# A change to a kernel

A Trainium2 kernel in Tile. Each change is traced through the code before it is run; then its result is given, and at the end why.

## The inputs

From the reference program:

~~~python
D_MODEL = 1024
BATCH = 1
SEQ = 512
DEPTH = 2
NUM_META = 16
MIX_WIDTH = D_MODEL
ATTN_HEADS = D_MODEL // 256
QK_NOPE_DIM = 128
QK_ROPE_DIM = 64
V_HEAD_DIM = 128
Q_LORA_RANK = 3 * D_MODEL // 8
KV_LORA_RANK = D_MODEL // 4
ATTN_WIDTH = ATTN_HEADS * V_HEAD_DIM
ATTN_SCALE = 1.0 / math.sqrt(QK_NOPE_DIM + QK_ROPE_DIM)
ROPE_THETA = 10000.0
Q_BLOCK = 128
SSM_WIDTH = MIX_WIDTH - ATTN_WIDTH
SSM_GROUP = 16
SSM_GROUPS = SSM_WIDTH // SSM_GROUP
SSM_STATE = 64
SSM_CHUNK = 128
DT_MIN = 0.001
DT_MAX = 0.1
IN_WIDTH = Q_LORA_RANK + KV_LORA_RANK + QK_ROPE_DIM + SSM_WIDTH
FFN_HIDDEN = -(-8 * D_MODEL // (3 * 256)) * 256
RMS_EPS = 1e-6
kernel_name = "hymba_mla_s5_hybrid_block"
~~~

The reference program's inputs, by name, type and shape:

~~~text
x: float32 [1, 512, 1024]
meta_tokens: float32 [16, 1024]
norm_mix_g: float32 [2, 1024]
w_in: float32 [2, 1024, 1216]
q_norm_g: float32 [2, 384]
w_uq: float32 [2, 384, 768]
kv_norm_g: float32 [2, 256]
w_ukv: float32 [2, 256, 1024]
ssm_a_re: float32 [2, 32, 64]
ssm_a_im: float32 [2, 32, 64]
ssm_log_dt: float32 [2, 32]
ssm_b_re: float32 [2, 32, 64, 16]
ssm_b_im: float32 [2, 32, 64, 16]
ssm_c_re: float32 [2, 32, 16, 64]
ssm_c_im: float32 [2, 32, 16, 64]
ssm_d: float32 [2, 512]
w_glu: float32 [2, 512, 512]
attn_out_g: float32 [2, 512]
ssm_out_g: float32 [2, 512]
w_o: float32 [2, 1024, 1024]
norm_ffn_g: float32 [2, 1024]
w_gate: float32 [2, 1024, 2816]
w_up: float32 [2, 1024, 2816]
w_down: float32 [2, 2816, 1024]
final_norm_g: float32 [1024]
~~~

## The kernel

This version passes the check below. Parts that the changes do not touch are left out, as marked.

~~~python
import math
from contextlib import ExitStack
import numpy as np
import concourse.bass as bass
import concourse.tile as tile
from concourse import mybir
from concourse._compat import with_exitstack
F32 = mybir.dt.float32
F32R = mybir.dt.float32r
BF16 = mybir.dt.bfloat16
I32 = mybir.dt.int32
AF = mybir.ActivationFunctionType
# ... lines 13 to 15 left out
SEQ = 512
DEPTH = 2
NM = 16
L = SEQ + NM
HALF = L // 2
NH = 4
# ... lines 22 to 37 stand in the diff
for _n, _k in (("mix", 8), ("q", 3), ("kv", 2), ("attn", 4), ("ssm", 4), ("ffn", 8), ("d", 4)):
    GAIN[_n] = (_c, _k)
    _c += _k
GAINS_L = _c
GAINS = GAINS_L * DEPTH + 8
@with_exitstack
def trunk(ctx: ExitStack, tc: tile.TileContext, A, out, dbg=None):
    nc = tc.nc
# ... lines 46 to 63 stand in the diff
        return ps.tile([128, 2, 512], F32, tag="acc", name=name)
    def halves(ap):
        return ap.rearrange("p (a b) -> p a b", a=2)
    def pv(p):
        return p[:, :, 0:HALF]
    def dump(name, ap):
        if name in dbg:
            nc.sync.dma_start(dbg[name], ap)
    def tt(e, o, a, b, op):
        e.tensor_tensor(out=o, in0=a, in1=b, op=op)
    def mul(e, o, a, b):
        tt(e, o, a, b, ALU.mult)
    h = []
    for k in range(8):
        t = cp.tile([128, L], F32, name=f"h{k}")
        nc.sync.dma_start(t, A["hT"][:, k, :])
        h.append(t)
    cst = cp.tile([128, 386], F32, name="cst")
    nc.scalar.dma_start(cst, A["cst"])
    gains = cp.tile([128, GAINS], F32, name="gains")
    nc.scalar.dma_start(gains, A["gains"])
    ident, ones = cst[:, 0:128], cst[:, 128:256]
    sneg, spos = cst[:, 384:385], cst[:, 385:386]
    rope = cp.tile([128, 2 * L], F32, name="rope")
# ... lines 88 to 93 left out
    def gain(l, n, k):
        c, _ = GAIN[n]
        c += l * GAINS_L + k
        return gains[:, c:c + 1]
    def wload(src, lo_on=V):
        n = src.shape[-1]
        raw = wp.tile([128, WC], F32, tag="raw", name="raw", bufs=3)
        nc.sync.dma_start(raw[:, :n], src)
        hi = wp.tile([128, WC], F32R, tag="whi", name="whi")
        lo = wp.tile([128, WC], F32R, tag="wlo", name="wlo")
        S.copy(hi[:, :n], raw[:, :n])
        tt(lo_on, lo[:, :n], raw[:, :n], hi[:, :n].bitcast(F32), ALU.subtract)
        return hi, lo
# ... lines 107 to 115 left out
    def linear(xs, src, evac, lo_on=V, ms=None):
        K = len(xs)
        per = src.shape[-1] // (K * 128)
        late = None
        for c in range(src.shape[0]) if ms is None else ms:
            w = wload(src[c], lo_on)
            for i in range(per):
                acc = acc2()
                product(acc, w, i * K * 128, xs)
                if late is not None:
                    evac(*late)
                late = c * per + i, acc
                yield
        evac(*late)
        yield
    def run(g):
        for _ in g:
            pass
    def split(dst, src, scale=None):
        hi, lo = dst
        if scale is None:
            S.copy(hi, src)
            tt(V, lo, src, hi.bitcast(F32), ALU.subtract)
        else:
# ... lines 140 to 154 stand in the diff
        V.tensor_scalar(out=y.bitcast(I32), in0=t.bitcast(I32), scalar1=-1, scalar2=0x5F3759DF, op0=ALU.mult, op1=ALU.add)
        for _ in range(3):
            mul(V, t, y, y)
# ... lines 158 to 165 stand in the diff
        S.activation(halves(row), acc[0:1, :, 0:HALF], AF.Copy, scale=1.0 / n, bias=eps)
        w = np_.tile([NC, 3 * CT], F32, tag="nw", name="nw", bufs=2)
        m, y, t = (w[:, i * CT:(i + 1) * CT] for i in range(3))
        nc.sync.dma_start(m, row)
        rsqrt(y, t, m)
# ... lines 171 to 177 stand in the diff
            nc.sync.dma_start(cols[:, 1:5], d[:, 16:L].rearrange("a (i p) -> p (a i)", p=128))
        return r
# ... lines 180 to 189 stand in the diff
        def rnd(o, x, c):
            E.tensor_scalar(out=o, in0=x, scalar1=c, scalar2=MAGIC, op0=ALU.mult, op1=ALU.add)
            E.tensor_scalar(out=o, in0=o, scalar1=-MAGIC, scalar2=None, op0=ALU.add)
        def stt(o, a, s, b, op0, op1):
            E.scalar_tensor_tensor(out=o, in0=a, scalar=s, in1=b, op0=op0, op1=op1)
        def exp(o, x):
            n, r, s = small("n"), small("r"), small("s")
            xc = small("xc")
            E.tensor_scalar(out=xc, in0=x, scalar1=-87.0, scalar2=88.0, op0=ALU.max, op1=ALU.min)
            rnd(n, xc, 1.4426950408889634)
            stt(r, n, -0.693359375, xc, ALU.mult, ALU.add)
            stt(r, n, 2.12194440e-4, r, ALU.mult, ALU.add)
# ... lines 202 to 208 stand in the diff
            stt(o, s, 1.0, e.bitcast(F32), ALU.add, ALU.mult)
        dt, mag, x, th = small("dt"), small("mag"), small("x"), small("th")
        exp(dt, ldt)
        yield
        mul(E, x, lr, dt)
        exp(mag, x)
        yield
        mul(E, th, li, dt)
        k, r, z, s, c = (small(n) for n in ("k", "r", "z", "s", "c"))
        rnd(k, th, 2.0 / math.pi)
# ... lines 219 to 230 left out
        yield
        m, am, b = small("m"), small("am"), small("b")
        rnd(m, k, 0.25)
        stt(m, m, -4.0, k, ALU.mult, ALU.add)
        stt(am, m, -1.0, m, ALU.mult, ALU.max)
        E.tensor_scalar(out=b, in0=am, scalar1=-1.0, scalar2=2.0, op0=ALU.mult, op1=ALU.add)
        mul(E, b, b, m)
        E.tensor_scalar(out=am, in0=am, scalar1=-1.0, scalar2=1.0, op0=ALU.mult, op1=ALU.add)
        cs, sn, t = small("cs"), small("sn"), small("t")
        mul(E, cs, am, c)
        mul(E, t, b, s)
        tt(E, cs, cs, t, ALU.subtract)
        mul(E, sn, am, s)
# ... lines 244 to 256 stand in the diff
            t1 = tq[:, 0:n]
            dr, di, ar, ai = re[:, d:d + n], im[:, d:d + n], re[:, a0:a0 + n], im[:, a0:a0 + n]
            mul(E, dr, ar, br)
            mul(E, t1, ai, bi)
            tt(E, dr, dr, t1, ALU.subtract)
            mul(E, di, ar, bi)
            mul(E, t1, ai, br)
            tt(E, di, di, t1, ALU.add)
        cmul(pr, pi, 2, 1, 1, pr[:, 1], pi[:, 1])
        cmul(pr, pi, 3, 2, 1, pr[:, 2], pi[:, 2])
        cmul(pr, pi, 5, 4, 1, pr[:, 4], pi[:, 4])
        yield
        nr, den, u = small("nr"), small("den"), small("u")
        CR, CI = small("CR"), small("CI")
        ni = pi[:, 1]
        E.tensor_scalar(out=nr, in0=pr[:, 1], scalar1=-1.0, scalar2=None, op0=ALU.add)
        mul(E, den, lr, lr)
        mul(E, u, li, li)
        tt(E, den, den, u, ALU.add)
        V.reciprocal(out=den, in_=den)
        mul(E, CR, nr, lr)
        mul(E, u, ni, li)
        tt(E, CR, CR, u, ALU.add)
        mul(E, CR, CR, den)
        mul(E, CI, ni, lr)
# ... lines 282 to 293 stand in the diff
            S.activation(pir[:, j], pi[:, 7 - j], AF.Copy, scale=sneg)
        S.activation(pr, pr, AF.Copy, scale=spos)
        S.activation(pi, pi, AF.Copy, scale=-1.0)
        yield
        mag8 = cp.tile([128, NL], F32, tag="mag8", name="mag8", bufs=DEPTH)
        mul(E, mag8, mag, mag)
        mul(E, mag8, mag8, mag8)
        mul(E, mag8, mag8, mag8)
        def square(dr, di, ar, ai):
            q = small("q")
            mul(E, q, ai, ai)
            mul(E, dr, ar, ar)
            tt(E, dr, dr, q, ALU.subtract)
            stt(di, ar, 2.0, ai, ALU.mult, ALU.mult)
        def power2(a, n):
            for i in range(n):
                b2 = small("e0"), small("e1")
# ... lines 311 to 318 stand in the diff
        E.tensor_scalar(out=a[1], in0=a[1], scalar1=sneg, scalar2=None, op0=ALU.mult)
        for x, n in ((lo, 3), (hi, 4)):
            E.memset(x[0][:, 0], 1.0)
# ... lines 322 to 330 left out
            yield
        prm["mag8", l] = mag8
        prm.update(prr=prr, pir=pir, CR=CRk, CIn=CIn, CIp=CIp, prs=pr, pim=pi, lo=lo, hi=hi)
    def prep_tables(l, q, ea, eb):
        gs = slice(q * 8, q * 8 + 8)
        def big(ap, ax, n):
            return ap[:, :, gs].rearrange("p t g -> p g t").unsqueeze(ax).to_broadcast([128, 8, 9, 8])
        hi = [big(x, 3, 9) for x in prm["hi"]]
        lo = [big(x, 2, 8) for x in prm["lo"]]
# ... lines 340 to 346 stand in the diff
            nc.sync.dma_start(dst[:, x * 8 * TW:(x + 1) * 8 * TW], t)
            yield
        mats["tab", l, q] = dst
# ... lines 350 to 356 stand in the diff
            return ap[:, gs].unsqueeze(2).to_broadcast([128, 4, HC])
        bb1, bb2, t = (raw[:, i * 64:(i + 1) * 64].rearrange("p (g h) -> p g h", g=4) for i in (4, 5, 6))
        for o, x, y, ci in ((bb1, b1, b2, "CIn"), (bb2, b2, b1, "CIp")):
            mul(ea, o, x, bh(prm["CR"]))
            mul(ea, t, y, bh(prm[ci]))
            tt(ea, o, o, t, ALU.add)
        yield
        def power(E, dst, tmp, x1, x2, p1, p2, n):
            def bt(ap):
                return ap.unsqueeze(2).to_broadcast([128, 4, n, HC])
            def bp(ap):
                return ap[:, :, gs].rearrange("p t g -> p g t").unsqueeze(3).to_broadcast([128, 4, n, HC])
            mul(E, dst, bt(x1), bp(p1))
# ... lines 370 to 387 stand in the diff
        mats["c8", l, u] = dst
# ... lines 389 to 395 stand in the diff
        mats["k", l, u] = dst
        yield
    def prep(l, ea, eb):
        yield from prep_small(l)
        for q in range(4):
            yield from prep_quarter(l, q, ea, eb)
    def prep_quarter(l, q, ea, eb):
        yield from prep_tables(l, q, ea, eb)
        for u in range(2):
            yield from prep_mats(l, q * 2 + u, ea, eb)
# ... lines 406 to 412 stand in the diff
                split((x[:, 0], x[:, 1]), h[k], gain(self.l, self.n, k))
                self.xs.append(x)
            self.sq.add(h[k])
        def R(self):
# ... lines 417 to 511 stand in the diff
                S.copy(sw[b * 32:(b + 1) * 32], src[(b ^ 1) * 32:((b ^ 1) + 1) * 32])
            mul(V, src, src, rcos)
            mul(V, sw, sw, rsin)
            tt(V, src, src, sw, ALU.add)
            split((dst[:, 0], dst[:, 1]), src)
        ud = [dp.tile([CT, 128, NC], F32, name=f"ud{l}_{q}") for q in range(4)]
# ... lines 518 to 529 stand in the diff
            tt(V, halves(t), pv(acc), halves(R()), ALU.mult)
            if m == 6:
                rope_to(kr, t)
                return
            if m < 6:
                i, xs2, sq, g = m - 4, ckv, sqkv, "kv"
            else:
# ... lines 537 to 588 stand in the diff
            Pw, off = wide("P"), 0
            for i in range(5):
                n, w = (16 if i == 0 else 128), ends[i]
                acc = acc2("sc")
                spans = [(0, 0, max(256, w))] if i < 4 else [(0, 0, HALF), (1, HALF, HALF)]
                qs = slice(tt0[i], tt0[i] + 128)
                for a, s0, sn in spans:
                    o, ks = acc[:, a, 0:sn], slice(s0, s0 + sn)
                    for j, (qi, ki) in enumerate(((0, 0), (0, 1), (1, 0))):
                        T.matmul(o, qn[hd][:, qi, qs], kn[hd][:, ki, ks], start=j == 0, stop=False)
                        T.matmul(o, qr[hd // 2][rows, qi, qs], kr[rows, ki, ks], start=False,
                                 stop=j == 2 and i == 4 and a == 0)
                dg = acc[:, 0, 0:16] if i == 0 else acc[:, 0, w - 128:w] if i < 4 else acc[:, 1, 136:264]
                mw = 16 if i == 0 else 128
                T.matmul(dg, identb, maskb[:, 0:mw], start=False, stop=True)
                sv = acc[0:n, 0, 0:w] if i < 4 else acc[0:n, :, 0:HALF]
                Pi = Pw[:, off:off + w]
                off += w
                po = Pi[0:n, 0:w] if i < 4 else halves(Pi)[0:n]
                st3 = np_.tile([128, 4], F32, tag="st", name="st")
                V.tensor_reduce(out=st3[0:n, 0:1], in_=sv, axis=AX.X if i < 4 else AX.XY, op=ALU.max)
                V.tensor_scalar(out=st3[0:n, 1:2], in0=st3[0:n, 0:1], scalar1=-SCALE, scalar2=None, op0=ALU.mult)
                S.activation(po, sv, AF.Exp, bias=st3[0:n, 1:2], scale=SCALE, accum_out=st3[0:n, 2:3])
                V.reciprocal(out=st3[0:n, 3:4], in_=st3[0:n, 2:3])
                V.tensor_scalar(out=Pi[0:n, 0:w], in0=Pi[0:n, 0:w], scalar1=st3[0:n, 3:4], scalar2=None, op0=ALU.mult)
                Ps.append(Pi)
                yield
        def values(hd, Ps):
            tiles = [pair("PT") for _ in range(4)]
            PT = [tiles[0], tiles[1], tiles[2], tiles[3], tiles[3]]
# ... lines 619 to 621 left out
            for j in range(5):
                sn, s0 = (16 if j == 0 else 128), tt0[j]
                pt = acc2("ptr")
                for i in range(j, 5):
                    n = 16 if i == 0 else 128
                    o = pt[0:sn, 1, 256:272] if i == 0 else pt[0:sn, (i - 1) // 2, ((i - 1) % 2) * 128:((i - 1) % 2) * 128 + 128]
                    T.transpose(o, Ps[i][0:n, s0:s0 + sn], ident[0:n, 0:n])
                x = PT[j]
                def part(c0, c1, src):
                    n = src.shape[0]
                    v = (lambda ap: ap) if len(src.shape) == 2 else halves
                    split((v(x[0:n, 0, c0:c1]), v(x[0:n, 1, c0:c1])), src)
                if j < 2:
                    part(0, 512, pt[0:sn, :, 0:256])
                    if j == 0:
                        part(512, 528, pt[0:sn, 1, 256:272])
# ... lines 638 to 644 left out
                yield
            acc = acc2("pvo")
            for a in range(2):
                js = range(3) if a == 0 else range(5)
                for j in js:
                    sn = 16 if j == 0 else 128
# ... lines 651 to 688 stand in the diff
            if not Ra:
                Ra.append(rnorm(sqa.acc, 512))
            t = single("wo")
            tt(V, halves(t), pv(acc), halves(Ra[0]), ALU.mult)
            tt(P, h[m], h[m], t, ALU.add)
        Rs = []
        def ev_ssm(m, acc):
            if not Rs:
                Rs.append(rnorm(sqs.acc, 512, 16 * EPS))
            t = single("wo")
            tt(V, halves(t), pv(acc), halves(Rs[0]), ALU.mult)
            hv = h[m].rearrange("p (c j) -> p j c", j=CT)
# ... lines 701 to 709 stand in the diff
        R2 = []
        def ev_up(i, ga, ua, hid):
            if not R2:
                R2.append(single("R2"))
                S.activation(R2[0], nf.R(), AF.Copy, scale=0.5)
            gt = wide("g")
            g, th = gt[:, 0:L], gt[:, L:2 * L]
            tt(V, halves(g), pv(ga), halves(nf.R()), ALU.mult)
            S.activation(th, g, AF.Tanh, scale=0.5)
            V.scalar_tensor_tensor(out=g, in0=th, scalar=1.0, in1=g, op0=ALU.add, op1=ALU.mult)
            tt(V, halves(th), pv(ua), halves(R2[0]), ALU.mult)
            mul(V, g, g, th)
# ... lines 722 to 727 stand in the diff
            last = t0 + ph == NHT
            for i in range(t0, t0 + ph):
# ... lines 730 to 735 stand in the diff
                ev_up(i, ga, ua, hid)
                step(nxt, 2)
            for m in range(8):
                w = wload(A["w_down"][l, m][:, t0 * 128:(t0 + ph) * 128])
                acc = acc2("da")
                product(acc, w, 0, hid)
                tt(V, halves(h[m]), pv(acc), halves(h[m]), ALU.add)
                if last:
# ... lines 744 to 749 stand in the diff
    for k in range(8):
        norms_in[0].add(k)
    for l in range(DEPTH):
        layer(l, norms_in[l], norms_in[l + 1], prep(l + 1, P, P) if l + 1 < DEPTH else iter(()))
    sq = norms_in[DEPTH].sq
    acc = acc2("nacc")
    for a in range(2):
        T.matmul(acc[:, a, 0:HALF], ones, sq.acc[:, a * HALF:(a + 1) * HALF], start=True, stop=True)
    m, y, t = single("fm"), single("fy"), single("ft")
    V.tensor_scalar(out=halves(m), in0=pv(acc), scalar1=1.0 / D, scalar2=EPS, op0=ALU.mult, op1=ALU.add)
    rsqrt(y, t, m)
    for k in range(8):
        o = single("o")
        V.scalar_tensor_tensor(out=o, in0=h[k], scalar=gains[:, GAINS_L * DEPTH + k:GAINS_L * DEPTH + k + 1], in1=y,
                               op0=ALU.mult, op1=ALU.mult)
        nc.sync.dma_start(out[:, k, :], o[:, NM:])
def _tiles(w, per):
    l, k, m = w.shape
    k, m = k // 128, m // 128
    w = w.reshape(l, k, 128, m // per, per, 128).transpose(0, 3, 2, 4, 1, 5)
    return np.ascontiguousarray(w).reshape(l, m // per, 128, per * k * 128)
def _constants():
    cst = np.zeros((128, 386), np.float32)
    cst[:, 0:128] = np.eye(128)
    cst[:, 128:256] = 1.0
    cst[:, 256:384] = np.where(np.arange(128)[None, :] <= np.arange(128)[:, None], 0.0, -1e30)
    cst[:, 384] = np.where(np.arange(128) < 64, -1.0, 1.0)
    cst[:, 385] = -cst[:, 384]
    inv = (1.0 / (np.float32(10000.0) ** (np.arange(0, 64, 2, dtype=np.float32) / np.float32(64)))).astype(np.float32)
    ang = np.arange(L, dtype=np.float32)[:, None] * inv[None, :]
    c, s = np.cos(ang).T, np.sin(ang).T
    rope = np.concatenate([np.concatenate([c, c, c, c]), np.concatenate([-s, s, -s, s])], axis=1).astype(np.float32)
    return cst, np.ascontiguousarray(rope)
def _layout(i):
    perm = np.arange(512).reshape(4, 8, 16).transpose(0, 2, 1).reshape(-1)
    a = {}
    h0 = np.concatenate([i["meta_tokens"], i["x"][0]], axis=0)
    a["hT"] = np.ascontiguousarray(h0.T.reshape(8, 128, L).transpose(1, 0, 2))
    w = i["w_in"]
    kr = w[:, :, 640:704]
# ... lines 790 to 801 stand in the diff
    a["w_gate"] = _tiles(i["w_gate"], 1)
    a["w_up"] = _tiles(i["w_up"], 1)
    a["w_down"] = _tiles(i["w_down"], 1)
    def col(v, k):
        return v.reshape(k, 128).T
    g = []
    for l in range(DEPTH):
        g += [col(i["norm_mix_g"][l], 8), col(i["q_norm_g"][l], 3), col(i["kv_norm_g"][l], 2), col(i["attn_out_g"][l], 4),
              col(i["ssm_out_g"][l][perm], 4), col(i["norm_ffn_g"][l], 8), col(i["ssm_d"][l][perm], 4)]
    g.append(col(i["final_norm_g"], 8))
    a["gains"] = np.concatenate(g, axis=1)
    re, im = (np.concatenate([x, x], axis=2).transpose(0, 2, 1) for x in (i["ssm_a_re"], i["ssm_a_im"]))
    dt = np.broadcast_to(i["ssm_log_dt"][:, None, :], (DEPTH, 128, G))
    a["ssmp"] = np.concatenate([re, im, dt], axis=2)
    def gph(x):
        return x.transpose(0, 2, 1, 3).reshape(DEPTH, 64, 8, 64).transpose(0, 2, 1, 3)
    br, bi = gph(i["ssm_b_re"]), gph(i["ssm_b_im"])
    cr, ci = gph(i["ssm_c_re"].transpose(0, 1, 3, 2)), gph(i["ssm_c_im"].transpose(0, 1, 3, 2))
    top = np.concatenate([br, bi, cr, ci], axis=3)
    bot = np.concatenate([bi, br, ci, cr], axis=3)
    a["ssmbc"] = np.concatenate([top, bot], axis=2)
    a["cst"], a["rope"] = _constants()
    return {k: np.ascontiguousarray(v) for k, v in a.items()}
def build(arrays, debug=()):
    import concourse.bacc as bacc
    nc = bacc.Bacc("TRN2", target_bir_lowering=False, num_devices=1)
    A = {k: nc.dram_tensor(k, v.shape, mybir.dt.from_np(v.dtype), kind="ExternalInput").ap() for k, v in arrays.items()}
# ... lines 829 to 840 left out
~~~

## The check

Each version is built for the chip and then run in the instruction-level simulator with its race detector on. The run must end, and the outputs must be finite and agree with the reference within bounds. A version can fail by a data race, a semaphore race, a deadlock, NaN or inf, wrong values, a read of memory that it has not written, or a refusal by the build. The simulator fills memory that was never written with NaN and refuses most reads of bytes that still belong to an earlier tile. Tile gives a tile its slot at its first write; tiles of one tag take their slots in the order in which the code first writes them, while other ready work may be reordered; a deadlock over slots is found when the kernel is built.

## Change 1, to the kernel above

~~~diff
--- before.py
+++ after.py
@@ -22,16 +22,18 @@
 G = 32
 HC = 16
 CT = 8
+PAIRS = 16
+SINGLES = 7
 NC = L // CT
 FFN = 2816
 NHT = FFN // 128
 EPS = 1e-6
 SCALE = 1.0 / math.sqrt(192.0)
 FFN_PHASES = (8, 7, 7)
-WEAVE = ((2, 2, 1), (1, 1, 1))
+WEAVE = ((7, 2, 1), (1, 1, 1))
 MAGIC = 12582912.0
 WC = 1024
-SW = 576
+SW = 528
 TW = 72
 GAIN = {}
 _c = 0
@@ -46,18 +48,25 @@
     dbg = dbg or {}
     def pool(name, bufs=1, **kw):
         return ctx.enter_context(tc.tile_pool(name=name, bufs=bufs, **kw))
-    cp, wp, pp, gp = pool("cp"), pool("wp", 2), pool("pp", 21), pool("gp", 4)
-    sp, qp, tp, np_ = pool("sp", 6), pool("qp", 11), pool("tp", 18), pool("np", 12)
+    cp, wp, pp = pool("cp"), pool("wp", 2), pool("pp", PAIRS)
+    sp, vp, np_ = pool("sp", SINGLES), pool("vp", 6), pool("np", 8)
     ps, ps1 = pool("ps", 3, space=bass.MemoryType.PSUM), pool("ps1", 2, space=bass.MemoryType.PSUM)
     dp = pool("dp", space=bass.MemoryType.DRAM)
     V, S, P, T = nc.vector, nc.scalar, nc.gpsimd, nc.tensor
     def pair(name):
         return pp.tile([128, 2, L], F32R, tag="pair", name=name)
-    def single(name, w=L, p=sp):
-        t = p.tile([128, SW], F32, tag="single", name=name)
-        return t[:, :w]
-    def side(name, w=L):
-        return single(name, w, qp)
+    def single(name):
+        return sp.tile([128, L], F32, tag="single", name=name)
+    scope = {}
+    def enter(n):
+        leave()
+        scope["cm"] = tc.tile_pool(name=f"{n}{len(mats)}", bufs=1)
+        scope["p"] = scope["cm"].__enter__()
+    def leave():
+        if "cm" in scope:
+            scope.pop("cm").__exit__(None, None, None)
+    def side(tag, w, bufs, name=None, dt=F32):
+        return scope["p"].tile([128, w], dt, tag=tag, name=name or tag, bufs=bufs)
     def wide(name):
         return sp.tile([128, 1360], F32, tag="wide", name=name, bufs=2)
     def acc2(name="acc"):
@@ -140,15 +149,14 @@
             S.activation(hi, src, AF.Copy, scale=scale)
             V.scalar_tensor_tensor(out=lo, in0=src, scalar=scale, in1=hi.bitcast(F32), op0=ALU.mult, op1=ALU.subtract)
     class Squares:
-        def __init__(self, name, get=single, on=V):
-            self.acc, self.name, self.get, self.on = None, name, get, on
-        def add(self, src):
+        def __init__(self, on=V):
+            self.acc, self.on = None, on
+        def add(self, src, spare=False):
+            t = src if spare else single("sq")
+            S.activation(t, src, AF.Square)
             if self.acc is None:
-                self.acc = self.get(self.name)
-                S.activation(self.acc, src, AF.Square)
+                self.acc = t
             else:
-                t = self.get(self.name + "t")
-                S.activation(t, src, AF.Square)
                 tt(self.on, self.acc, self.acc, t, ALU.add)
     def rsqrt(y, t, m):
         V.tensor_single_scalar(out=t.bitcast(I32), in_=m.bitcast(I32), scalar=1, op=ALU.logical_shift_right)
@@ -158,8 +166,8 @@
             V.scalar_tensor_tensor(out=t, in0=t, scalar=-0.5, in1=m, op0=ALU.mult, op1=ALU.mult)
             V.scalar_tensor_tensor(out=y, in0=t, scalar=1.5, in1=y, op0=ALU.add, op1=ALU.mult)
     norms = [0]
-    def rnorm(sq, n, eps=EPS, get=single, cols=None):
-        row = single("row")[0:1]
+    def rnorm(sq, n, eps=EPS, cols=None):
+        row = np_.tile([1, L], F32, tag="row", name="row", bufs=1)
         acc = acc2("nacc")
         for a in range(2):
             T.matmul(acc[0:1, a, 0:HALF], ones[:, 0:1], sq[:, a * HALF:(a + 1) * HALF], start=True, stop=True)
@@ -171,7 +179,7 @@
         d = dp.tile([1, L], F32, name=f"norm{norms[0]}")
         norms[0] += 1
         nc.sync.dma_start(d, y)
-        r = get("nr")
+        r = single("nr")
         nc.sync.dma_start(r, d.to_broadcast([128, L]))
         if cols is not None:
             nc.sync.dma_start(cols[0:16, 0:1], d[:, 0:16].rearrange("a p -> p a"))
@@ -180,10 +188,10 @@
     NL = G
     prm, mats = {}, {}
     def small(name):
-        return tp.tile([128, NL], F32, tag="small", name=name)
+        return side("small", NL, 24, name)
     def prep_small(l):
         E = V
-        raw = side("ssmp", 3 * NL)
+        raw = side("ssmp", 3 * NL, 1)
         nc.scalar.dma_start(raw, A["ssmp"][l])
         lr, li, ldt = small("lr"), raw[:, NL:2 * NL], raw[:, 2 * NL:3 * NL]
         E.tensor_scalar(out=lr, in0=raw[:, 0:NL], scalar1=-1e-4, scalar2=None, op0=ALU.min)
@@ -202,7 +210,7 @@
             E.tensor_scalar(out=s, in0=r, scalar1=1.0 / 5040, scalar2=None, op0=ALU.mult)
             for c in (1.0 / 720, 1.0 / 120, 1.0 / 24, 1.0 / 6, 0.5, 1.0):
                 stt(s, s, c, r, ALU.add, ALU.mult)
-            e = tp.tile([128, NL], I32, tag="int", name="e", bufs=2)
+            e = side("int", NL, 2, "e", I32)
             E.tensor_scalar(out=n, in0=n, scalar1=127.0, scalar2=None, op0=ALU.add)
             V.tensor_copy(e, n)
             V.tensor_single_scalar(out=e, in_=e, scalar=23, op=ALU.logical_shift_left)
@@ -244,13 +252,13 @@
         mul(E, t, b, c)
         tt(E, sn, sn, t, ALU.add)
         yield
-        pw = side("pw", 18 * NL)
+        pw = side("pw", 18 * NL, 1)
         pr, pi = (x.rearrange("p (t g) -> p t g", t=9) for x in (pw[:, 0:9 * NL], pw[:, 9 * NL:18 * NL]))
         E.memset(pr[:, 0], 1.0)
         E.memset(pi[:, 0], 0.0)
         mul(E, pr[:, 1], mag, cs)
         mul(E, pi[:, 1], mag, sn)
-        tq = tp.tile([128, 4 * NL], F32, tag="tq", name="tq", bufs=2)
+        tq = side("tq", 4 * NL, 2)
         tq = tq.rearrange("p (t g) -> p t g", t=4)
         def cmul(re, im, d, n, a0, br, bi):
             br, bi = (x.unsqueeze(1).to_broadcast([128, n, NL]) for x in (br, bi))
@@ -282,12 +290,12 @@
         mul(E, u, nr, li)
         tt(E, CI, CI, u, ALU.subtract)
         mul(E, CI, CI, den)
-        cc = tp.tile([128, 4 * NL], F32, tag="cc", name="cc", bufs=1)
+        cc = side("cc", 3 * NL, 1)
         CRk, CIn, CIp = (cc[:, i * NL:(i + 1) * NL] for i in range(3))
         V.tensor_copy(CRk, CR)
         E.tensor_scalar(out=CIn, in0=CI, scalar1=sneg, scalar2=None, op0=ALU.mult)
         E.tensor_scalar(out=CIp, in0=CI, scalar1=spos, scalar2=None, op0=ALU.mult)
-        pf = side("pf", 16 * NL)
+        pf = side("pf", 16 * NL, 1)
         prr, pir = (x.rearrange("p (t g) -> p t g", t=8) for x in (pf[:, 0:8 * NL], pf[:, 8 * NL:16 * NL]))
         for j in range(8):
             S.copy(prr[:, j], pr[:, 7 - j])
@@ -311,8 +319,8 @@
                 square(*b2, *a)
                 a = b2
             return a
-        lo_ = side("el", 16 * NL)
-        hi_ = side("eh", 18 * NL)
+        lo_ = side("el", 16 * NL, 1)
+        hi_ = side("eh", 18 * NL, 1)
         lo = [x.rearrange("p (t g) -> p t g", t=8) for x in (lo_[:, 0:8 * NL], lo_[:, 8 * NL:16 * NL])]
         hi = [x.rearrange("p (t g) -> p t g", t=9) for x in (hi_[:, 0:9 * NL], hi_[:, 9 * NL:18 * NL])]
         a = power2((cs, sn), 3)
@@ -340,7 +348,7 @@
         v = lambda ap: ap.rearrange("p (g a b) -> p g a b", g=8, b=8)
         dst = dp.tile([128, 2 * 8 * TW], F32, name=f"tab{l}_{q}")
         for x, E in ((0, ea), (1, eb)):
-            t, c = side("tab", 8 * TW), side("tabt", 8 * TW)
+            t, c = (side(f"tab{x}", 8 * TW, 2, n) for n in ("tab", "tabt"))
             mul(E, v(t), hi[0], lo[x])
             mul(E, v(c), hi[1], lo[1 - x])
             tt(E, t, t, c, ALU.add if x else ALU.subtract)
@@ -350,7 +358,7 @@
     def prep_mats(l, u, ea, eb):
         g0 = u * 4
         gs = slice(g0, g0 + 4)
-        raw = side("bc", 512)
+        raw = side("bc", 448, 2)
         nc.scalar.dma_start(raw[:, 0:256], A["ssmbc"][l, u])
         b1, b2, c1, c2 = (raw[:, i * 64:(i + 1) * 64].rearrange("p (g h) -> p g h", g=4) for i in range(4))
         def bh(ap):
@@ -370,18 +378,18 @@
             mul(E, tmp, bt(x2), bp(p2))
             tt(E, dst, dst, tmp, ALU.add)
         v4 = lambda ap: ap.rearrange("p (g t h) -> p g t h", g=4, h=HC)
-        X, tmp = side("X", 512), side("Xt", 512)
+        X, tmp = side("X", 512, 4), side("X", 512, 4, "Xt")
         power(ea, v4(X), v4(tmp), bb1, bb2, prm["prr"], prm["pir"], 8)
         pt = ps1.tile([128, 512], F32, tag="one", name="pt")
         for g in range(4):
             T.transpose(pt[:, g * 128:(g + 1) * 128], X[:, g * 128:(g + 1) * 128], ident)
-        XT = side("XT", 512)
+        XT = tmp
         S.copy(XT, pt)
         dst = dp.tile([128, 512], F32, name=f"xt{l}_{u}")
         nc.sync.dma_start(dst, XT)
         mats["xt", l, u] = dst
         yield
-        C, tmp = side("C", 576), side("Ct", 576)
+        C, tmp = side("C", 576, 3), side("C", 576, 3, "Ct")
         power(eb, v4(C), v4(tmp), c1, c2, prm["prs"], prm["pim"], 9)
         dst = dp.tile([128, 4, 128], F32, name=f"c8{l}_{u}")
         nc.sync.dma_start(dst, C.rearrange("p (g w) -> p g w", g=4)[:, :, 16:144])
@@ -389,7 +397,7 @@
         pk = ps1.tile([128, 512], F32, tag="one", name="pk")
         for g in range(4):
             T.matmul(pk[0:16, g * 128:(g + 1) * 128], bb1[:, g, :], C[:, g * 144:g * 144 + 128], start=True, stop=True)
-        K = side("K", 512)
+        K = tmp[:, 0:512]
         S.copy(K[0:16], pk[0:16])
         dst = dp.tile([16, 512], F32, name=f"k{l}_{u}")
         nc.sync.dma_start(dst, K[0:16])
@@ -406,7 +414,7 @@
     class Normed:
         def __init__(self, l, n):
             self.l, self.n, self.xs, self.r = l, n, [], None
-            self.sq = Squares("sq")
+            self.sq = Squares()
         def add(self, k):
             if self.n is not None:
                 x = pair("x")
@@ -417,95 +425,99 @@
             if self.r is None:
                 self.r = rnorm(self.sq.acc, D)
             return self.r
-    def ssm_states(l, q, ud):
-        U = side("U")
-        nc.sync.dma_start(U.rearrange("p (g c) -> p g c", c=NC), ud[q].rearrange("j (h g) c -> (j h) g c", h=HC))
-        ct, st = side("ct", 8 * TW), side("st", 8 * TW)
-        for x, t in enumerate((ct, st)):
-            nc.sync.dma_start(t, mats["tab", l, q][:, x * 8 * TW:(x + 1) * 8 * TW])
-        gc = lambda ap: ap.rearrange("p (g c) -> p g c", c=TW)[:, :, 0:NC]
-        g3 = lambda ap: ap.rearrange("p (g c) -> p g c", c=NC)
-        v, t = side("v"), side("vt")
-        for hf in range(2):
-            xt = side("xt", 512)
-            nc.sync.dma_start(xt, mats["xt", l, q * 2 + hf])
-            va = ps1.tile([128, 512], F32, tag="one", name="va")
-            for i in range(4):
-                g = hf * 4 + i
-                T.matmul(va[:, i * NC:(i + 1) * NC], xt[:, i * 128:(i + 1) * 128], U[:, g * NC:(g + 1) * NC], start=True, stop=True)
-            va, gs = g3(va[:, 0:HALF]), slice(hf * 4, hf * 4 + 4)
-            for b in (0, 64):
-                o = 64 - b
-                mul(V, g3(t)[o:o + 64, gs], va[b:b + 64], gc(st)[b:b + 64, gs])
-            mul(V, g3(v)[:, gs], va, gc(ct)[:, gs])
-        yield
-        tt(V, v, v, t, ALU.add)
-        z = t
-        for g in range(8):
-            m8 = prm["mag8", l][:, q * 8 + g:q * 8 + g + 1].to_broadcast([128, NC])
-            V.tensor_tensor_scan(g3(z)[:, g], m8, g3(v)[:, g], 0.0, ALU.mult, ALU.add)
-        yield
+    gc = lambda ap: ap.rearrange("p (g c) -> p g c", c=NC)
+    def ssm_states(l, u, ud):
+        q, hf = divmod(u, 2)
+        U = side("U", HALF, 4)
+        nc.sync.dma_start(gc(U), ud[q].rearrange("j (h g) c -> (j h) g c", h=HC)[:, hf * 4:hf * 4 + 4, :])
+        xt = side("xt", 512, 2)
+        nc.sync.dma_start(xt, mats["xt", l, u])
+        tab = side("cs", 8 * TW, 2)
+        nc.sync.dma_start(tab.rearrange("p (x w) -> p x w", x=2),
+                          mats["tab", l, q].rearrange("p (x w) -> p x w", x=2)[:, :, hf * 4 * TW:(hf + 1) * 4 * TW])
+        ct, st = (tab[:, x * 4 * TW:(x + 1) * 4 * TW].rearrange("p (g c) -> p g c", c=TW)[:, :, 0:NC] for x in range(2))
+        va = ps1.tile([128, 512], F32, tag="one", name="va")
+        for i in range(4):
+            T.matmul(va[:, i * NC:(i + 1) * NC], xt[:, i * 128:(i + 1) * 128], U[:, i * NC:(i + 1) * NC], start=True, stop=True)
+        va = gc(va[:, 0:HALF])
+        yield
+        v, t = side("v", HALF, 3), side("v", HALF, 3, "vt")
         for b in (0, 64):
             o = 64 - b
-            mul(V, g3(v)[o:o + 64], g3(z)[b:b + 64], gc(st)[b:b + 64])
-        mul(V, gc(ct), g3(z), gc(ct))
-        sv = t
-        s3 = g3(sv)
+            mul(V, gc(t)[o:o + 64], va[b:b + 64], st[b:b + 64])
+        mul(V, gc(v), va, ct)
+        tt(V, v, v, t, ALU.add)
+        sv = side("S", HALF, 4)
+        z, s3 = gc(t), gc(sv)
+        for i in range(4):
+            g = u * 4 + i
+            m8 = prm["mag8", l][:, g:g + 1].to_broadcast([128, NC])
+            V.tensor_tensor_scan(z[:, i], m8, gc(v)[:, i], 0.0, ALU.mult, ALU.add)
+        yield
+        for b in (0, 64):
+            o = 64 - b
+            mul(V, gc(v)[o:o + 64], z[b:b + 64], st[b:b + 64])
+        mul(V, ct, z, ct)
         P.memset(s3[:, :, 0:1], 0.0)
-        tt(V, s3[:, :, 1:NC], gc(ct)[:, :, 0:NC - 1], g3(v)[:, :, 0:NC - 1], ALU.subtract)
-        dump(f"S{l}_{q}", sv)
+        tt(V, s3[:, :, 1:NC], ct[:, :, 0:NC - 1], gc(v)[:, :, 0:NC - 1], ALU.subtract)
         yield
         return U, sv
-    def ssm_out(l, q, U, sv, ud, yd, G2):
-        ys = side("ys")
-        for hf in range(2):
-            mt = side("mt", 512)
-            mt3 = mt.rearrange("p (g w) -> p g w", g=4)
-            P.memset(mt, 0.0)
-            kd = mats["k", l, q * 2 + hf].rearrange("p (g w) -> p g w", g=4)
-            for i in range(8):
-                nc.sync.dma_start(mt3[i * 16:(i + 1) * 16, :, i * 16:128], kd[:, :, 0:128 - 16 * i])
-            c8 = side("c8", 512)
-            nc.sync.dma_start(c8, mats["c8", l, q * 2 + hf].rearrange("p g w -> p (g w)"))
-            ya = ps1.tile([128, 512], F32, tag="one", name="ya")
-            for i in range(4):
-                g = hf * 4 + i
-                o = ya[:, i * NC:(i + 1) * NC]
-                T.matmul(o, mt3[:, i, :], U[:, g * NC:(g + 1) * NC], start=True, stop=False)
-                T.matmul(o, c8[:, i * 128:(i + 1) * 128], sv[:, g * NC:(g + 1) * NC], start=False, stop=True)
-            S.copy(ys[:, hf * HALF:(hf + 1) * HALF], ya[:, 0:HALF])
-        nc.sync.dma_start(yd[q].rearrange("j (h g) c -> (j h) g c", h=HC), ys.rearrange("p (g c) -> p g c", c=NC))
-        yield
-        y, u = side("y"), side("u2")
+    def ssm_out(l, u, U, sv, yd):
+        q, hf = divmod(u, 2)
+        mt = side("mt", 512, 2)
+        mt3 = mt.rearrange("p (g w) -> p g w", g=4)
+        P.memset(mt, 0.0)
+        kd = mats["k", l, u].rearrange("p (g w) -> p g w", g=4)
+        for i in range(8):
+            nc.sync.dma_start(mt3[i * 16:(i + 1) * 16, :, i * 16:128], kd[:, :, 0:128 - 16 * i])
+        c8 = side("c8", 512, 2)
+        nc.sync.dma_start(c8, mats["c8", l, u].rearrange("p g w -> p (g w)"))
+        ya = ps1.tile([128, 512], F32, tag="one", name="ya")
+        for i in range(4):
+            c = slice(i * NC, (i + 1) * NC)
+            T.matmul(ya[:, c], mt3[:, i, :], U[:, c], start=True, stop=False)
+            T.matmul(ya[:, c], c8[:, i * 128:(i + 1) * 128], sv[:, c], start=False, stop=True)
+        ys = side("ys", HALF, 2)
+        S.copy(ys, ya[:, 0:HALF])
+        nc.sync.dma_start(yd[q].rearrange("j (h g) c -> (j h) g c", h=HC)[:, hf * 4:hf * 4 + 4, :], gc(ys))
+        yield
+    def ssm_gelu(l, q, ud, yd, G2):
+        y, t = side("y", L, 2), side("y", L, 2, "u2")
         nc.sync.dma_start(y.rearrange("p (j c) -> p j c", j=CT), yd[q].rearrange("j p c -> p j c"))
-        nc.sync.dma_start(u.rearrange("p (j c) -> p j c", j=CT), ud[q].rearrange("j p c -> p j c"))
-        V.scalar_tensor_tensor(out=y, in0=u, scalar=gain(l, "d", q), in1=y, op0=ALU.mult, op1=ALU.add)
-        t = u
+        nc.sync.dma_start(t.rearrange("p (j c) -> p j c", j=CT), ud[q].rearrange("j p c -> p j c"))
+        V.scalar_tensor_tensor(out=y, in0=t, scalar=gain(l, "d", q), in1=y, op0=ALU.mult, op1=ALU.add)
         S.activation(t, y, AF.Square)
         S.activation(t, t, AF.Copy, scale=0.044715, bias=1.0)
         mul(V, t, t, y)
         S.activation(t, t, AF.Tanh, scale=math.sqrt(2.0 / math.pi))
         V.scalar_tensor_tensor(out=t, in0=t, scalar=1.0, in1=y, op0=ALU.add, op1=ALU.mult)
-        x = gp.tile([128, 2, L], F32R, tag="g2", name="G2")
+        x = scope["p"].tile([128, 2, L], F32R, tag="g2", name="G2", bufs=4)
         split((x[:, 0], x[:, 1]), t)
         G2.append(x)
         dump(f"g{l}_{q}", t)
         yield
-    def ssm(l, ud, yd, G2, ready):
-        if l == 0:
-            yield from prep_small(0)
-        for q in range(4):
-            if l == 0:
-                yield from prep_quarter(l, q, V, P)
-            while q not in ready:
-                yield
-            U, sv = yield from ssm_states(l, q, ud)
-            yield from ssm_out(l, q, U, sv, ud, yd, G2)
+    def ssm(l, ud, yd, G2):
+        st = {}
+        def states(u):
+            st[u] = yield from ssm_states(l, u, ud)
+        for i in range(10):
+            gens = []
+            if i < 8:
+                gens.append(states(i))
+            if 1 <= i <= 8:
+                gens.append(ssm_out(l, i - 1, *st.pop(i - 1), yd))
+            if i >= 3 and i % 2 == 1:
+                gens.append(ssm_gelu(l, (i - 3) // 2, ud, yd, G2))
+            while gens:
+                for g in list(gens):
+                    if next(g, gens) is gens:
+                        gens.remove(g)
+                    yield
     def layer(l, nin, nout, nxt):
         R = nin.R
         cq, ckv = [None] * 3, [None] * 2
         kr = pair("kr")
-        sqq, sqkv = Squares("sqq", on=P), Squares("sqkv", on=P)
+        sqq, sqkv = Squares(P), Squares(P)
         def rope_to(dst, src):
             sw = single("sw")
             for b in range(4):
@@ -518,12 +530,11 @@
         yd = [dp.tile([CT, 128, NC], F32, name=f"yd{l}_{q}") for q in range(4)]
         def ev_in(m, acc):
             if m < 4:
-                u = side("u")
+                u = single("u")
                 perm = "p a (c j) -> p a c j"
                 tt(V, u.rearrange("p (j a c) -> p a c j", a=2, j=CT), pv(acc).rearrange(perm, j=CT),
                    halves(R()).rearrange(perm, j=CT), ALU.mult)
                 nc.sync.dma_start(ud[m].rearrange("j p c -> p j c"), u.rearrange("p (j c) -> p j c", j=CT))
-                ready.add(m)
                 dump(f"u{l}_{m}", u)
                 return
             t = single("z")
@@ -537,52 +548,61 @@
                 i, xs2, sq, g = m - 7, cq, sqq, "q"
             x = pair("c" + g)
             split((x[:, 0], x[:, 1]), t, gain(l, g, i))
-            sq.add(t)
+            sq.add(t, True)
             xs2[i] = x
-        G2 = []
-        ready = set()
-        sd = ssm(l, ud, yd, G2, ready)
-        ra, rb, rc = WEAVE[l]
         def step(g, n=1):
             for _ in range(n):
                 next(g, None)
-        for m in linear(nin.xs, A["w_in"][l], ev_in, P):
-            step(sd, ra)
+        ra, rb, rc = WEAVE[l]
+        first = prep(0, V, P) if l == 0 else iter(())
+        if l == 0:
+            enter("prep")
+        for m, _ in enumerate(linear(nin.xs, A["w_in"][l], ev_in, P)):
+            if m == 0:
+                nin.R()
+            step(first, ra)
+        run(first)
+        enter("side")
+        G2 = []
+        sd = ssm(l, ud, yd, G2)
         rv = np_.tile([128, 5], F32, tag="rv", name="rv", bufs=1)
         Rkv = rnorm(sqkv.acc, 256, cols=rv)
         Rq = rnorm(sqq.acc, 384)
         tt0 = [0, 16, 144, 272, 400]
         kn, qn, qr = [None] * 4, [None] * 4, [None] * 2
-        def scaled(dst, r):
-            def ev(m, acc):
-                t = single("z")
-                tt(V, halves(t), pv(acc), halves(r), ALU.mult)
-                x = pair("qk")
-                if m >= 4:
-                    rope_to(x, t)
-                    qr[m - 4] = x
-                else:
-                    split((x[:, 0], x[:, 1]), t)
-                    dst[m] = x
-            return ev
-        for _ in linear(ckv, A["w_uk"][l], scaled(kn, Rkv), P):
-            step(sd, rb)
-        vs = []
-        wv = wload(A["w_uv"][l], P)
-        for i in range(5):
-            n = 16 if i == 0 else 128
-            pvv = acc2("pvv")[:, 0]
-            for k in range(2):
-                for j, (xi, wt) in enumerate(((0, wv[0]), (0, wv[1]), (1, wv[0]))):
-                    T.matmul(pvv, ckv[k][:, xi, tt0[i]:tt0[i] + 128], wt[:, k * 512:(k + 1) * 512],
-                             start=k == 0 and j == 0, stop=k == 1 and j == 2)
-            x = pair("v")
-            split((x[0:n, 0, 0:512], x[0:n, 1, 0:512]), pvv[0:n], rv[0:n, i:i + 1])
-            vs.append(x)
-            step(sd, rb)
-        for _ in linear(cq, A["w_uq"][l], scaled(qn, Rq), P):
-            step(sd, rb)
-        am, sqa = [], Squares("sqa", on=P)
+        def ev_k(m, acc):
+            t = single("z")
+            tt(V, halves(t), pv(acc), halves(Rkv), ALU.mult)
+            kn[m] = pair("k")
+            split((kn[m][:, 0], kn[m][:, 1]), t)
+        def ev_q(m, acc):
+            t = single("z")
+            tt(V, halves(t), pv(acc), halves(Rq), ALU.mult)
+            x = pair("q")
+            if m % 3 == 2:
+                rope_to(x, t)
+                qr[m // 3] = x
+            else:
+                split((x[:, 0], x[:, 1]), t)
+                qn[m // 3 * 2 + m % 3] = x
+        vs = {}
+        def values_of(hp):
+            wv = wload(A["w_uv"][l, hp], P)
+            for i in range(5):
+                n = 16 if i == 0 else 128
+                pvv = acc2("pvv")[:, 0, 0:256]
+                for k in range(2):
+                    for j, (xi, wt) in enumerate(((0, wv[0]), (0, wv[1]), (1, wv[0]))):
+                        T.matmul(pvv, ckv[k][:, xi, tt0[i]:tt0[i] + 128], wt[:, k * 256:(k + 1) * 256],
+                                 start=k == 0 and j == 0, stop=k == 1 and j == 2)
+                x = vp.tile([128, 2, 256], F32R, tag="v", name="v")
+                split((x[0:n, 0], x[0:n, 1]), pvv[0:n], rv[0:n, i:i + 1])
+                vs[hp, i] = x
+                yield
+        def qkv(hp):
+            yield from linear(ckv, A["w_uk"][l], ev_k, P, (hp,))
+            yield from linear(cq, A["w_uq"][l], ev_q, P, range(hp * 3, hp * 3 + 3))
+        am, sqa = [], Squares(P)
         ends = [16, 144, 272, 400, 528]
         def scores(hd, Ps):
             rows = slice(64 * (hd % 2), 64 * (hd % 2) + 64)
@@ -651,38 +671,44 @@
                     w = 272 if j == 0 and a == 1 else 256
                     c = a * 256 - (256 if j == 3 else 0)
                     for z, (vi, pi) in enumerate(((0, 0), (0, 1), (1, 0))):
-                        T.matmul(acc[:, a, 0:w], vs[j][0:sn, vi, hd * 128:(hd + 1) * 128], PT[j][0:sn, pi, c:c + w],
+                        T.matmul(acc[:, a, 0:w], vs[hd // 2, j][0:sn, vi, hd % 2 * 128:hd % 2 * 128 + 128], PT[j][0:sn, pi, c:c + w],
                                  start=j == 0 and z == 0, stop=j == js[-1] and z == 2)
             ao = single("ao")
             S.copy(halves(ao[:, 16:528]), acc[:, :, 0:256])
             S.copy(ao[:, 0:16], acc[:, 1, 256:272])
             x = pair("am")
             split((x[:, 0], x[:, 1]), ao, gain(l, "attn", hd))
-            sqa.add(ao)
+            dump(f"ao{l}_{hd}", ao)
+            sqa.add(ao, True)
             am.append(x)
-            dump(f"ao{l}_{hd}", ao)
             yield
-        old = iter(())
-        for hd in range(NH):
-            Ps = []
-            new = scores(hd, Ps)
-            for _ in range(6):
-                step(new)
-                step(old)
+        def weave(*gens):
+            gens = list(gens)
+            while gens:
+                for g in list(gens):
+                    if next(g, gens) is gens:
+                        gens.remove(g)
                 step(sd, rc)
-            old = values(hd, Ps)
-        for _ in old:
-            step(sd, rc)
+        Ps = [[] for _ in range(NH)]
+        for _ in qkv(0):
+            step(sd, rb)
+        weave(scores(0, Ps[0]), values_of(0))
+        weave(scores(1, Ps[1]), qkv(1))
+        weave(scores(2, Ps[2]), values(0, Ps[0]))
+        weave(scores(3, Ps[3]), values(1, Ps[1]))
+        weave(values_of(1))
+        weave(values(2, Ps[2]))
+        weave(values(3, Ps[3]))
         run(sd)
-        sm, sqs = [], Squares("sqs", on=P)
+        sm, sqs = [], Squares(P)
         def ev_glu(m, acc):
             th, g2 = single("gl"), single("g2")
             S.activation(halves(th), pv(acc), AF.Tanh, scale=0.25)
             tt(P, g2, G2[m][:, 0].bitcast(F32), G2[m][:, 1].bitcast(F32), ALU.add)
             V.scalar_tensor_tensor(out=g2, in0=th, scalar=1.0, in1=g2, op0=ALU.add, op1=ALU.mult)
-            sqs.add(g2)
             x = pair("sm")
             split((x[:, 0], x[:, 1]), g2, gain(l, "ssm", m))
+            sqs.add(g2, True)
             sm.append(x)
         Ra = []
         def ev_attn(m, acc):
@@ -701,9 +727,9 @@
             tt(V, hv, hv, t.rearrange("p (j c) -> p j c", j=CT), ALU.add)
             nf.add(m)
         nf = Normed(l, "ffn")
-        run(linear(am, A["w_oa"][l], ev_attn, V, (0, 1)))
         run(linear(G2, A["w_glu"][l], ev_glu, P))
-        run(linear(am, A["w_oa"][l], ev_attn, V, (2, 3)))
+        leave()
+        run(linear(am, A["w_oa"][l], ev_attn, V))
         run(linear(sm, A["w_os"][l], ev_ssm, V))
         for k in range(8):
             dump(f"hm{l}_{k}", h[k])
@@ -722,6 +748,8 @@
             x = pair("hid")
             split((x[:, 0], x[:, 1]), g)
             hid.append(x)
+        if l + 1 < DEPTH:
+            enter("prep")
         t0 = 0
         for ph in FFN_PHASES:
             hid = []
@@ -730,6 +758,7 @@
                 wg = wload(A["w_gate"][l, i])
                 ga = acc2("ga")
                 product(ga, wg, 0, nf.xs)
+                nf.R()
                 wu = wload(A["w_up"][l, i])
                 ua = acc2("ua")
                 product(ua, wu, 0, nf.xs)
@@ -744,6 +773,7 @@
                     nout.add(m)
             t0 += ph
         run(nxt)
+        leave()
         for k in range(8):
             dump(f"hf{l}_{k}", h[k])
     norms_in = [Normed(0, "mix"), Normed(1, "mix"), Normed(None, None)]
@@ -790,12 +820,13 @@
     cols = np.concatenate([w[:, :, 704:][:, :, perm], w[:, :, 384:640], kr, kr, w[:, :, 0:384]], axis=2)
     a["w_in"] = _tiles(cols, 1)
     q = i["w_uq"].reshape(DEPTH, 384, 4, 192)
-    cols = np.concatenate([q[..., :128].reshape(DEPTH, 384, 512), q[..., 128:].reshape(DEPTH, 384, 256)], axis=2)
-    a["w_uq"] = _tiles(cols, 2)
+    cols = np.concatenate(
+        [q[:, :, g:g + 2, c:c + n].reshape(DEPTH, 384, 2 * n) for g in (0, 2) for c, n in ((0, 128), (128, 64))], axis=2)
+    a["w_uq"] = _tiles(cols, 1)
     kv = i["w_ukv"].reshape(DEPTH, 256, 4, 256)
-    a["w_uk"] = _tiles(np.ascontiguousarray(kv[..., :128]).reshape(DEPTH, 256, 512), 4)
-    v = np.ascontiguousarray(kv[..., 128:]).reshape(DEPTH, 2, 128, 512)
-    a["w_uv"] = np.ascontiguousarray(v.transpose(0, 2, 1, 3)).reshape(DEPTH, 128, 1024)
+    a["w_uk"] = _tiles(np.ascontiguousarray(kv[..., :128]).reshape(DEPTH, 256, 512), 2)
+    v = kv[..., 128:].reshape(DEPTH, 2, 128, 2, 256)
+    a["w_uv"] = v.transpose(0, 3, 2, 1, 4).reshape(DEPTH, 2, 128, 512)
     a["w_glu"] = _tiles(i["w_glu"][:, perm][:, :, perm], 2)
     a["w_oa"] = _tiles(i["w_o"][:, :512], 2)
     a["w_os"] = _tiles(i["w_o"][:, 512:][:, perm], 2)
~~~

### Trace

1. The hunks in order.
 - Constants: `PAIRS = 16`, `SINGLES = 7`, a new `WEAVE`, `SW = 528`.
 - Pools: `qp`, `gp` and `tp` go. `pp` has 16 buffers, `sp` 7, and `vp` (6) is new. `enter`/`leave` open scoped pools. `wide` keeps `bufs=2`, as the context line shows. `ps` keeps 3.
 - `Squares`: squares in place when `spare` is set.
 - `rnorm`: `row` moves to `np_`.
 - Prep tiles: each gets its own tag and buffer count. `XT` and `K` alias `tmp`.
 - The SSM: runs per unit `u` of 4 groups instead of per quarter, with U, v, S, xt, cs, mt, c8, ys, y and g2 tags.
 - `layer`: prep runs under w_in. q/k/v are made per head pair. A new `weave` replaces the loop over heads, and `values` reads `vs[hd // 2, j]`.
 - Output side: `leave()` after `w_glu`, one `w_oa` run, `nf.R()` early.
 - `_layout`: new `w_uq`, `w_uk` and `w_uv` orders.

2. Does SBUF still fit? In bytes per partition:
 - `cp`: h 16896, cst 1544, gains 74*4 = 296, rope 4224, mag8 256.
 - `wp`: 3*4096 + 4*4096 = 28672.
 - `pp`: 16*4224 = 67584. `sp`: 7*2112 + 2*5440 = 25664. `vp`: 12288. `np_`: row 2112 plus about 480 of small tiles.
 - These come to 160016.
 - Side scope: U 4224, xt 4096, cs 4608, v 3168, S 4224, mt 4096, c8 4096, ys 2112, y 4224, g2 16896, which is 51744. The prep scope is about 41.7 kB, so smaller.
 - `identb` and `maskb` are made in lines left out. At two bytes an element they would add 512. The fit is close, and the printed lines show no overflow.

3. Scopes. Layer 0 opens prep, `run(first)` drains it, `enter("side")` closes it, and `leave()` follows the last reader of G2 (`ev_glu`). FFN reopens prep, `run(nxt)` drains it, then `leave()`. The names use `len(mats)`: prep0, side28, prep28, side56, all different. `mag8` lives in `cp` with two buffers. Closed.

4. In-place squares. `sq.add(t, True)` comes after `split` has read `t`. `sqa.add(ao, True)` follows both `split` and `dump`, and `sqs.add(g2, True)` now follows `split`. The first `t` stays as the accumulator. Closed.

5. Layouts.
 - `w_uq` blocks for g=0 are head 0, head 1, rope of 0 and 1; for g=2, heads 2 and 3 and their rope. `ev_q` sends m=3 to `qn[2]`, m=4 to `qn[3]`, m=5 to `qr[1]`.
 - `w_uk` has chunks of 512 with K=2, so `per` = 2 and c=1 gives m=2,3.
 - `w_uv` is `[l, hp, 128, k*256+...]`, which matches `wt[:, k * 256:(k + 1) * 256]` and `hd % 2 * 128`. Values are right.

6. Prep aliases. `XT = tmp` is written after `power` has finished reading `tmp`, and `K = tmp[:, 0:512]` likewise. Tile orders both. `bc` uses i up to 6, so 7*64 = 448 columns, the new width. `C` has 3 buffers with two per unit; the fourth tile takes unit 0's C, whose readers come earlier in the code. Closed.

7. Pairs. w_in holds 8 x, 2 ckv, kr and 3 cq = 14. Up to the end of qkv(1) there are ckv 2, kr 1, cq 3, kn 4, qn 4, qr 2 = 16 at most. With values(0): ckv 2, kr, kn 2, qn 2, qr 1, PT 4, am 1 = 13. Fits. `vp`: the second pair's five tiles come after `values(1)`, the last reader of the first five. Closed.

8. Singles. During w_in there are nin's square accumulator until R is made, then R, two accumulators and u/z/sw temporaries. After it come Rkv, Rq, temporaries, and later sqa's accumulator. Below 7. Closed.

9. The SSM order. `ssm_out(i-1)` takes `st.pop(i - 1)`, set when trip i-1 ended. `ssm_gelu` at i=3 is quarter 0, whose units 0 and 1 were output at i=1 and 2. U and S have 4 buffers with two units live. Closed.

10. The `wide` slots in the attention weave. `Pw, off = wide("P"), 0` makes one tile per head, first written by `S.activation(po, sv, AF.Exp, ...)`, with `bufs=2`. The new order is:
 - `weave(scores(0, Ps[0]), values_of(0))`: P0 takes slot 0.
 - `weave(scores(1, Ps[1]), qkv(1))`: P1 takes slot 1. No `values` has run, so P0 is still to be read.
 - `weave(scores(2, Ps[2]), values(0, Ps[0]))`: P2 needs a slot while P0 and P1 are both unread.
 In the old loop `values(hd-1)` ran beside `scores(hd)`, so P0 was read out before `scores(2)` and two buffers sufficed. The new order lags by two heads and has three P tiles.

11. Can P2 still get slot 0, with `values(0)` scheduled ahead of the blocked exp? P0 is released after all transposes `T.transpose(o, Ps[i][0:n, s0:s0 + sn], ...)` for j = 0 to 4, since all Pi are slices of one tile. Each transpose writes `pt = acc2("ptr")`. That is tag "acc" of `ps`, 3 slots, which `acc2("sc")` shares.

12. `weave` alternates one yield each, so the "acc" tiles are coded as sc0, ptr0, sc1, ptr1, sc2, ptr2, sc3, ptr3, ... and are first written in that order. By hand:
 - sc0 takes slot 0. Its exp is blocked on P2's slot, so sc0 is not released.
 - ptr0 takes slot 1, is split into PT, and is released.
 - sc1 takes slot 2 and is held by its own exp into the same P2.
 - ptr1 takes slot 1 and is released.
 - sc2 takes slot 1 and is held.
 - ptr2 now needs a slot; all three are held by sc0, sc1 and sc2.
 These wait for P2, P2 waits for P0's release, and P0 waits for the transposes into ptr2, ptr3 and ptr4. The cycle is closed.

13. Could reordering break it? ptr2 cannot be first written before sc2 in the same tag. No other tag supplies P2: `wide` has 2 buffers, and P1 is read only in the next weave by `values(1)`. Lines 619 to 621 of `values` are left out, but they precede the j loop; an extra yield there would only put sc1 before ptr0. Then sc0, sc1, ptr0, sc2 fill up the same way. `sd` uses `ps1`, so it frees nothing in `ps`.

14. Remaining places. `nf.R()` between the ga and ua products allocates `nacc` while ga holds a slot: ga, nacc, ua make three at most. `ev_glu` before `w_oa` keeps am 4, G2 (scoped) and sm 4 within 16 pairs. Nothing earlier in program order fails.

15. The certain fault is the slot cycle in the third weave of layer 0: P2 against P0, through the three "acc" slots. It holds on every schedule and is met when the kernel is built. The narrow SBUF total is only a possibility. The forecast is a deadlock.

Verdict before the run: it deadlocks (chance of passing: 4 in 100).

### Result

The version deadlocked.

~~~text
DeadlockException: Deadlock detected!
Tile whi_2972 (needed by I-2974, InstTensorCopy from kernel.py::113) is waiting for a slot of tag 'whi' (without tag= or offset=, a tile's tag is its name) of pool 'wp' (bufs=2); all of that tag's slots are held by whi_2599, whi_2907.
Tile P_2183 (needed by I-2195, InstActivation from kernel.py::631) is waiting for a slot of tag 'wide' of pool 'sp' (bufs=2); all of that tag's slots are held by P_1718, P_1915.
Tile raw_3200 (needed by I-3201, InstDMACopy from kernel.py::110) is waiting for a slot of tag 'raw' (without tag= or offset=, a tile's tag is its name) of pool 'wp' (bufs=3); all of that tag's slots are held by raw_2970, raw_3057, raw_3138.
Tile ptr_2254 (needed by I-2255, InstMatmult from kernel.py::648) is waiting for a slot of tag 'acc' of pool 'ps' (bufs=3); all of that tag's slots are held by sc_2184, sc_2219, sc_2240.
If the tiles on a line above must be live at the same time, raise bufs= for their tag or give some of them another tag.
  line 868, in kernel: nc = build(arrays)
  line 862, in build: with tile.TileContext(nc, schedule_with_timeline_sim=True) as tc:
~~~

## Trying a fix

Step 12 found it: P_2183 is P2, barred by P_1718 and P_1915 in the two `wide` slots; ptr_2254 is ptr2, barred by sc_2184, sc_2219 and sc_2240. A repair needs each head read out before the second head after it; a third `wide` buffer would overrun step 2's total.

~~~diff
--- before.py
+++ after.py
@@ -694,9 +694,8 @@
             step(sd, rb)
         weave(scores(0, Ps[0]), values_of(0))
-        weave(scores(1, Ps[1]), qkv(1))
-        weave(scores(2, Ps[2]), values(0, Ps[0]))
-        weave(scores(3, Ps[3]), values(1, Ps[1]))
-        weave(values_of(1))
-        weave(values(2, Ps[2]))
+        weave(scores(1, Ps[1]), values(0, Ps[0]))
+        weave(qkv(1), values(1, Ps[1]))
+        weave(scores(2, Ps[2]), values_of(1))
+        weave(scores(3, Ps[3]), values(2, Ps[2]))
         weave(values(3, Ps[3]))
         run(sd)
~~~

P0 and P1 are read out before P2's first write, and P2 beside P3, so two `wide` slots suffice. The new risk is pairs while `qkv(1)` meets `values(1)`: ckv 2, kr 1, cq 3, am 1, PT 4, kn 2, qn 2, qr 1 make exactly 16; the next am follows the last PT read. The five new v tiles still follow `values(1)`. SBUF does not grow. A fault in later code, not yet reached, remains possible. Chance of passing: 77 in 100.

The patched version passed the check.

The run, not on a chip, confirms that the patch cures the fault. It gives up overlapping `scores(1)` with `qkv(1)` and `scores(2)` and `scores(3)` with values two heads back. "Would overrun step 2's total" should name the limit: 217200 against about 208 KiB. "A repair needs" is too strong: space freed elsewhere for a third `wide` buffer would also break this cycle. "Exactly 16" is a bound: by the printed yields PT is read out before qr is written, so at most 15.

## Why change 1 failed

The rule, from the slot order stated under the check: a tile that cannot get a slot blocks later tiles of its tag. Tiles whose readers wait for that slot keep their own slots. So the consumer that must free the slot cannot run once those tiles fill a tag that it shares with them; while that tag has a free slot and its earlier tiles have been first written, it can, as ptr0 and ptr1 did.

Before change 1, `values(hd-1)` ran beside `scores(hd)`, so each head was read out before the second head after it, with the same two `wide` buffers.

On a chip. The build stops while the instructions are being ordered, so no program exists and nothing reaches a chip.

The trace in hindsight. Steps 10 to 12 decided it, and the cause was right.

Step 13 is false in "P1 is read only in the next weave by `values(1)`". `scores(1)` also reads P1, in the in-place `V.tensor_scalar(out=Pi[0:n, 0:w], in0=Pi[0:n, 0:w], ...)`; `values(1)` holds its last read. Step 10's "P0 and P1 are both unread" has the same flaw, and the cycle stands. Step 1's "each gets its own tag" is also false: `X` and `Xt` share the tag `X`, `C` and `Ct` the tag `C`, and the `small` tiles one tag. Step 6 counts the shared `C` rightly.

The recount confirms 211760, 51744, 16 and 13. The two-byte size of `identb` and `maskb` in step 2 was a guess on left-out lines, and step 13 covered the left-out lines 619 to 621 conditionally, but not 638 to 644, which stand inside the j loop of `values`; the message's three sc tiles agree with step 12's order. The patched version has the same pools and passed, so space fits, and pairs and `vp` fit in its order.

To carry over. When a change reorders producers and consumers of a rotating tag, count the tiles live before the first consumer's last read. Then check whether the consumer shares another tag's slots with the blocked producer.
